# A change to a kernel

A Trainium2 kernel in raw Bass. Each change is traced through the code before it is run; then its result is given, and at the end why.

## The inputs

From the reference program:

~~~python
D_MODEL = 2048
BATCH = 1
SEQ = 512
DEPTH = 1
CHUNK = 64
SSM_WIDTH = D_MODEL // 2
SSM_GROUP = 16
N_SSM_GROUPS = SSM_WIDTH // SSM_GROUP
SSM_STATE = 64
DT_MIN = 1e-3
DT_MAX = 1e-1
HEAD_DIM = 64
N_HEADS = (D_MODEL // 2) // HEAD_DIM
N_KV_HEADS = max(1, N_HEADS // 8)
Q_PER_KV = N_HEADS // N_KV_HEADS
ATTN_WIDTH = N_HEADS * HEAD_DIM
KV_WIDTH = N_KV_HEADS * HEAD_DIM
WINDOW = 128
WINDOW_CHUNKS = WINDOW // CHUNK
KEY_BLOCK = WINDOW_CHUNKS * CHUNK
D_FF = -(-8 * D_MODEL // (3 * 256)) * 256
OFF_U = 0
OFF_Q = OFF_U + SSM_WIDTH
OFF_K = OFF_Q + ATTN_WIDTH
OFF_V = OFF_K + KV_WIDTH
OFF_GA = OFF_V + KV_WIDTH
OFF_GB = OFF_GA + D_MODEL
IN_WIDTH = OFF_GB + D_MODEL
RMS_EPS = 1e-6
NEG_INF = -1e30
kernel_name = 'hybrid_s5_swa_sink_chunk_encoder'
_drawn_inputs = setup_inputs
def setup_inputs(seed: int = 0) -> dict:
    key = jax.random.key(seed)
    ks = jax.random.split(key, 24)
    f32 = jnp.float32
    def nrm(k, shape, scale):
        return jax.random.normal(k, shape, f32) * scale
    nl, g, p, c = DEPTH, N_SSM_GROUPS, SSM_STATE, SSM_GROUP
    n_idx = jnp.arange(p, dtype=f32)
    return {
        'x': nrm(ks[0], (BATCH, SEQ, D_MODEL), 1.0),
        'norm1_g': 1.0 + nrm(ks[1], (nl, D_MODEL), 0.01),
        'w_in': nrm(ks[2], (nl, D_MODEL, IN_WIDTH), D_MODEL ** -0.5),
        'lam_re': -0.5 + nrm(ks[3], (nl, g, p), 0.01),
        'lam_im': math.pi * n_idx + nrm(ks[4], (nl, g, p), 0.01),
        'log_dt': jax.random.uniform(ks[5], (nl, g), f32, math.log(DT_MIN), math.log(DT_MAX)),
        'b_re': nrm(ks[6], (nl, g, p, c), c ** -0.5),
        'b_im': nrm(ks[7], (nl, g, p, c), c ** -0.5),
        'c_re': nrm(ks[8], (nl, g, c, p), p ** -0.5),
        'c_im': nrm(ks[9], (nl, g, c, p), p ** -0.5),
        'd_skip': nrm(ks[10], (nl, g, c), 1.0),
        'w_glu': nrm(ks[11], (nl, SSM_WIDTH, SSM_WIDTH), SSM_WIDTH ** -0.5),
        'b_glu': nrm(ks[12], (nl, SSM_WIDTH), 0.01),
        'sinks': nrm(ks[13], (nl, N_HEADS), 1.0),
        'w_a': nrm(ks[14], (nl, SSM_WIDTH, D_MODEL), SSM_WIDTH ** -0.5),
        'w_b': nrm(ks[15], (nl, ATTN_WIDTH, D_MODEL), ATTN_WIDTH ** -0.5),
        'w_o': nrm(ks[16], (nl, D_MODEL, D_MODEL), D_MODEL ** -0.5),
        'norm2_g': 1.0 + nrm(ks[17], (nl, D_MODEL), 0.01),
        'w_gate': nrm(ks[18], (nl, D_MODEL, D_FF), D_MODEL ** -0.5),
        'w_up': nrm(ks[19], (nl, D_MODEL, D_FF), D_MODEL ** -0.5),
        'w_down': nrm(ks[20], (nl, D_FF, D_MODEL), D_FF ** -0.5),
        'normf_g': 1.0 + nrm(ks[21], (D_MODEL,), 0.01),
    }
def setup_inputs(seed=0):
    import zlib
    import numpy as np
    out = dict(_drawn_inputs(seed))
    spreads = {}
    factors = {'norm1_g': 8.0,
     'lam_re': 64.0,
     'b_re': 2.934,
     'b_im': 2.974,
     'c_re': 2.954,
     'c_im': 2.958,
     'b_glu': 60.434,
     'sinks': 3.484,
     'norm2_g': 31.38,
     'normf_g': 30.548}
    for name, (base, spread) in spreads.items():
        noise = np.random.default_rng([zlib.crc32(name.encode()), seed]).standard_normal(out[name].shape)
        drawn = base * np.exp(spread * noise) if base else spread * noise
        out[name] = __import__('jax').numpy.asarray(drawn.astype(out[name].dtype))
    for name, factor in factors.items():
        out[name] = (out[name] * factor).astype(out[name].dtype)
    return out
~~~

## The kernel

This version passes the check below. Parts that the changes do not touch are left out, as marked.

~~~python
import math
from contextlib import ExitStack
import numpy as np
import concourse.bass as bass
from concourse import mybir
F32 = mybir.dt.float32
F32R = mybir.dt.float32r
ACT = mybir.ActivationFunctionType
ALU = mybir.AluOpType
AX = mybir.AxisListType
P = 128
D = 2048
T = 512
TT = T // P
KT = D // P
HALF = 1024
HT = HALF // P
IN_W = 6400
OFF_Q, OFF_K, OFF_V, OFF_GATE = 1024, 2048, 2176, 2304
DFF = 5632
UNIT = KT * P
NG, GC, NS = 64, 16, 64
L = 8
M = T // L
GP = NG // 2
GB = 8
SCAN = 7
NBLK = GP // GB
NCH, CH = 8, 64
CH_Y, CH_Z = 2, 6
PAIRS, HD = 8, 64
KEYS = 128
FB, FT = 4, 11
DK = [4, 4, 3]
NB = D // 512
EPS = 1e-6
NEG = -1e30
GELU_C = math.sqrt(2.0 / math.pi)
ROUND = 1.5 * 2.0 ** 23
TWO_PI = [6.28125, 0.0019340515136718750, 1.2556659146e-6]
KPAD = 7 * GC + L * GC
U_KV = 16
U_GATE = 18
U_GLU = 50
U_AB = 54
U_O = 70
U_FF = 86
FB_UNITS = 2 * FT + NB * len(DK)
U_END = U_FF + FB * FB_UNITS
class Chain:
    def __init__(self, eng, sem):
        self.eng, self.sem, self.base, self.n, self.saved = eng, sem, 0, 0, []
    def count(self, ins):
        ins.then_inc(self.sem, 1)
        self.n += 1
    def __call__(self, ins):
        self.count(ins)
        self.eng.wait_ge(self.sem, self.base + self.n)
    def enter(self, j, per):
        self.saved.append(self.base + self.n)
        self.base, self.n = self.saved[-1] + j * per, 0
    def leave(self, times, per):
        assert self.n == per, (self.n, per)
        self.base, self.n = self.saved.pop() + times * per, 0
def build(nc, x, norm1_g, w_in, lam_re, lam_im, log_dt, b_re, b_im, c_re, c_im, d_skip, w_glu, b_glu,
# ... lines 66 to 68 left out
    with ctx:
        base = -(-nc.sbuf_base // 32) * 32
        end = nc.sbuf_usable_end
        def at(name, shape, kb, dt=F32):
            off = base + int(kb * 1024)
            assert off + 4 * int(np.prod(shape[1:])) <= end, name
            return nc.alloc_sbuf_tensor_at(name, shape, dt, offset=off)
        def sem(name):
            return ctx.enter_context(nc.semaphore(name))
# ... lines 78 to 85 left out
        stat = at("stat", [P, 4, TT], 112.71875)
# ... lines 87 to 93 left out
        ssq_p = at("ssq_p", [P, 2, TT], 113)
        a8 = at("a8", [P, 2, 2, GP], 113.5)
        A = 114
        xt = at("xt", [P, TT, D], A)
# ... lines 98 to 153 left out
        bank = [ctx.enter_context(nc.psum_tensor(f"bank{i}", [P, 512], F32)) for i in range(8)]
# ... lines 155 to 157 left out
        units_done = sem("units_done")
# ... lines 159 to 163 left out
        ssq_ready, var_ready = sem("ssq_ready"), sem("var_ready")
        root_ready, rstd_ready = sem("root_ready"), sem("rstd_ready")
        xa_ready = sem("xa_ready")
        xn_ready = sem("xn_ready")
# ... lines 168 to 194 left out
        xres_here, normf_here = sem("xres_here"), sem("normf_here")
# ... lines 196 to 202 left out
        def k_rows(w):
            return w[0].rearrange("(k p) n -> p k n", p=P)
# ... lines 205 to 208 left out
        def slot(tile, p, width):
            return tile[:, p, :].rearrange("p (k n) -> p k n", n=width)
        def arrived(q, p):
            return 16 * q + 16
        block = ctx.enter_context(nc.Block())
        def apart(eng):
            eng.wait_ge(vec_ready, 1)
        @block.sync
        def _(sp):
# ... lines 218 to 221 left out
            for t in range(TT):
                sp.dma_start(xt[:, t, :], x_v[:, t, :]).then_inc(x_here[t], 16)
            def load(u, p, src, dst, first=False):
                if not first:
                    sp.wait_ge(lo_ready, u - 1)
                sp.dma_start(dst, src).then_inc(raw_here[p], 16)
            def load_in(b, first=False):
                cols = [b * P, b * P + NBLK * P, b * (2 * P) + OFF_Q, b * (2 * P) + (OFF_Q + P)]
                for i, c in enumerate(cols):
                    load(4 * b + i, i % 2, win_v[:, :, bass.ds(c, P)], slot(raw, i % 2, P), first=first and i < 2)
# ... lines 232 to 235 left out
            load(U_KV + 1, 1, win_v[:, :, OFF_V:OFF_V + P], slot(raw, 1, P))
            def load_gates(n, y=None, first=False):
                for i in range(4):
                    load(4 * n + (U_GATE + i), i % 2, win_v[:, :, bass.ds(n * (4 * P) + (OFF_GATE + i * P), P)],
# ... lines 240 to 283 left out
        def _(pool):
# ... lines 285 to 297 left out
            def times(dst, n, xs, ys):
                def part(x0, r):
                    return powers[:, x0:x0 + n, r, :]
                def one(r):
                    return powers[:, ys:ys + 1, r, :].to_broadcast([P, n, GP])
                t = p_tmp[:, 0:n, :]
                own(v.tensor_tensor(t, part(xs, 1), one(1), ALU.mult))
                own(v.tensor_tensor(part(dst, 0), part(xs, 0), one(0), ALU.mult))
                own(v.tensor_tensor(part(dst, 0), part(dst, 0), t, ALU.subtract))
                own(v.tensor_tensor(t, part(xs, 1), one(0), ALU.mult))
                own(v.tensor_tensor(part(dst, 1), part(xs, 0), one(1), ALU.mult))
                own(v.tensor_tensor(part(dst, 1), part(dst, 1), t, ALU.add))
            times(2, 1, 1, 1)
            times(3, 2, 1, 2)
# ... lines 312 to 326 left out
            own(v.tensor_tensor(b_sb[:, 0], b_sb[:, 0], t1, ALU.subtract))
            v.tensor_tensor(b_sb[:, 1], b_sb[:, 1], t0, ALU.add).then_inc(b_scaled, 1)
            pool.memset(k_row[:, :, 0:7 * GC], 0.0).then_inc(krow_zero, 1)
            with pool.Fori(0, NBLK) as b:
# ... lines 331 to 334 left out
                pool.wait_ge(u_stored, 32 * b + 32)
                pool.wait_ge(units_done, 4 * b + 3)
                apart(pool)
                for r in range(L):
# ... lines 339 to 350 left out
            def copy(dst, src):
                shape = [P] + [int(n) for n in dst.shape[1:]]
                return pool.tensor_tensor(dst, src, sc_one[:, :, :, :].to_broadcast(shape), ALU.mult)
            own(pool.memset(sc_one[:, :, :, :], 1.0))
            own(copy(sc_w[:, 0:1], state[:, 0:1]))
            with pool.Fori(0, (M - 1) // SCAN) as m:
# ... lines 357 to 359 left out
                for i in range(SCAN):
                    prev, cur = sc_w[:, i], sc_w[:, i + 1]
                    own(pool.tensor_tensor(sc_t[:, :], prev.unsqueeze(1).to_broadcast([P, 2, 2, GP]), a8[:, :],
                                           ALU.mult))
                    own(pool.tensor_tensor(cur, cur, sc_t[:, 0], ALU.add))
                    own(pool.tensor_tensor(cur, cur, sc_t[:, 1, ::-1, :], ALU.add))
                own.count(copy(sc_w[:, 0:1], sc_w[:, SCAN:]))
                own(copy(state[:, bass.ds(m * SCAN + 1, SCAN)], sc_w[:, 1:]))
                own.leave((M - 1) // SCAN, 3 * SCAN + 3)
            own(pool.memset(st_c[:, :, :, 0:1], 0.0))
            with pool.Fori(0, NBLK) as b:
                pool.wait_ge(units_done, 4 * b + (2 + U_GATE + 4 * CH_Y))
                apart(pool)
                for r in range(2):
                    pool.tensor_copy(st_c[:, r, :, 1:M],
                                     state[:, 0:M - 1, r, bass.ds(b * GB, GB)].rearrange("p m g -> p g m")
                                     ).then_inc(st_staged, 1)
                pool.wait_ge(y_stored, 128 * b + 128)
            pool.wait_ge(zz_ready, HT)
            for i in range(2):
                pool.wait_ge(gate_st[i], 16 * 16)
            for i in range(2):
                for e in range(2):
                    pool.dma_start(gate_in[:, i, e, :], gate_s[16 * e + i]).then_inc(gin_here[i], 16)
            with pool.Fori(1, 8) as j:
                for i in range(2):
                    pool.wait_ge(mrg_ready, 2 * j + i - 1)
                    apart(pool)
                    for e in range(2):
                        pool.dma_start(gate_in[:, i, e, :], gate_s[2 * j + (16 * e + i)]).then_inc(gin_here[i], 16)
            pool.wait_ge(units_done, 2 + U_O)
            for t in range(TT):
                pool.dma_start(x1[:, t, :], x_v[:, t, :]).then_inc(xres_here, 16)
            pool.wait_ge(mlo_ready, KT)
            pool.dma_start(normf[:, :], normf_g.partition_broadcast(P)).then_inc(normf_here, 16)
            pool.wait_ge(normf_here, 16)
            for n in range(NB):
                cols = slice(512 * n, 512 * n + 512)
                for t in range(TT):
                    pool.wait_ge(tok_free, 4 + NB * TT * FB + TT * n + t + 1)
                    pool.tensor_tensor(xg[:, t, cols], x1[:, t, cols], normf[:, cols], ALU.mult
                                       ).then_inc(by_g_ready, 1)
        @block.scalar
        def _(act):
            run = nc.scalar.activation
            def hi(q, p, here, n=UNIT):
                act.wait_ge(raw_here[p], here)
                act.wait_ge(units_done, 2 * q + (p + 1))
                run(w_hi[:, p, 0:n], raw[:, p, 0:n], ACT.Copy).then_inc(hi_ready, 1)
            def unit_done(q, p):
                act.wait_ge(units_done, 2 * q + (p + 3))
            def square(src, t, cols, scratch, sums):
                run(scratch, src[:, t, cols], ACT.Square, accum_out=sums[:, t:t + 1]).then_inc(ssq_ready, 1)
            def early_squares(c, src, scratch):
                for t in range(TT):
                    act.wait_ge(tok_free, 4 + NB * TT * (FB if c == 2 else 0) + TT * (NB - 2) + t + 1)
                    square(src, t, slice(0, D - 512), scratch[:, t, 0:D - 512], ssq_p[:, 0])
            def norm_tile(c, t, dst, done):
                act.wait_ge(var_ready, TT * c + t + 1)
                run(stat[:, 2, t:t + 1], stat[:, 1, t:t + 1], ACT.Sqrt).then_inc(root_ready, 1)
                act.wait_ge(rstd_ready, TT * c + t + 1)
                src = x1 if c == 1 else dst
                run(dst[:, t, HALF:], src[:, t, HALF:], ACT.Copy, scale=stat[:, 3, t:t + 1]).then_inc(done, 1)
            def transposed(c, g0, q, here):
                for k in range(KT):
                    act.wait_ge(tr_done, c * KT + k + 1)
                    run(act_hi[:, k, :], bank[1 + k % 7][:, :], ACT.Copy, scale=vec_t[:, g0 + k:g0 + k + 1]
                        ).then_inc(nhi_ready, 1)
                    if k == KT // 2:
                        hi(q, 1, here)
            scratch = act_lo[:, :, :].rearrange("p (t k) n -> p t (k n)", t=TT)
            act.dma_start(ident[:, :], ident_c[:, :]).then_inc(ident_here, 16)
            for r0, v, n in ((0, norm1_g[0], KT), (16, norm2_g[0], KT),
                             (32, d_skip[0].rearrange("g c -> (g c)"), HT), (40, b_glu[0], HT)):
                act.dma_start(vec_raw[r0:r0 + n, :], v.rearrange("(k p) -> k p", p=P)).then_inc(const_here, 16)
            act.dma_start(sink_raw[:, :], sinks[0].partition_broadcast(P)).then_inc(const_here, 16)
            act.wait_ge(dt_here, 48)
            run(dt_r[:, :], dt_r[:, :], ACT.Exp).then_inc(dt_exp, 1)
            act.wait_ge(mag_arg, 1)
            run(lam[:, 2], lam[:, 2], ACT.Exp).then_inc(mag_ready, 1)
            act.wait_ge(ang_ready, 1)
            run(lam[:, 5], lam[:, 4], ACT.Sin, scale=0.5)
            run(lam[:, 6], lam[:, 4], ACT.Sin).then_inc(sin_ready, 1)
            for t in range(TT):
                act.wait_ge(x_here[t], 16)
                square(xt, t, slice(0, D), scratch[:, t], stat[:, 0])
                norm_tile(0, t, xt, xn_ready)
            hi(0, 0, arrived(0, 0))
            act.wait_ge(vec_ready, 1)
            run(b_half[:, :], vec_t[:, 40:48], ACT.Copy, scale=0.5).then_inc(read_out, 2)
            transposed(0, 0, 0, arrived(0, 1))
            def mixer_inputs(b, first):
                def step(i):
                    if not (first and i == 0):
                        hi(2 * b + (i + 1) // 2, (i + 1) % 2, arrived(2 * b + (i + 1) // 2, 0))
                    unit_done(2 * b + i // 2, i % 2)
                for i in range(2):
                    step(i)
                    if first and i == 0:
                        for e in (2, 3, 0, 1):
                            act.wait_ge(par_t, 2 + (e + 2) % 4)
                            run((b_sb if e < 2 else c_sb)[:, e % 2].rearrange("p g c -> p c g"),
                                bank[2 + e][:, :].rearrange("p (c g) -> p c g", g=GP), ACT.Copy).then_inc(par_out, 1)
                    run(u_p[:, i].rearrange("p s m -> p m s"), bank[i][:, :].rearrange("p (m s) -> p m s", s=L),
                        ACT.Copy).then_inc(read_out, 1)
                step(2)
                run(q_t[:, 2 * b, :], bank[0][:, :], ACT.Copy).then_inc(read_out, 1)
                for e in range(4):
                    act.wait_ge(bint_done, 4 * b + (e + 1))
                    run(bin_t[:, e // 2, 4 * (e % 2):4 * (e % 2) + 4, :],
                        bank[2 + e][:, :].rearrange("p (g w) -> p g w", w=P), ACT.Copy).then_inc(bint_ready, 1)
                act.wait_ge(k_done, b + 1)
                if first:
                    act.wait_ge(krow_zero, 1)
                else:
                    act.wait_ge(tab_stored, 48 * b)
                for e in range(2):
                    run(k_row[:, 4 * e:4 * e + 4, 7 * GC:], bank[6 + e][0:GP, :].rearrange("p (g w) -> p g w", w=P),
                        ACT.Copy).then_inc(krow_ready, 1)
                step(3)
                run(q_t[:, 2 * b + 1, :], bank[1][:, :], ACT.Copy).then_inc(read_out, 1)
                act.wait_ge(x_done, b + 1)
                for r in range(2):
                    run(state[:, :, r, bass.ds(b * GB, GB)].rearrange("p m g -> p g m"),
                        bank[2 + r][:, :].rearrange("p (g m) -> p g m", m=M), ACT.Copy).then_inc(state_in, 1)
            mixer_inputs(0, True)
            with act.Fori(1, NBLK) as b:
# ... lines 487 to 489 left out
            act.wait_ge(pads, 1)
            run(k_pad[0:64, 0, CH:], bank[0][0:64, :], ACT.Copy).then_inc(kv_ev, 1)
            run(k_pad[64:P, 1, CH:], bank[0][64:P, :], ACT.Copy).then_inc(read_out, 1)
            act.wait_ge(kv_ev, 1)
            act.wait_ge(read_out, U_KV + 3)
# ... lines 495 to 498 left out
            unit_done(8, 1)
            run(v_t[:, CH:], bank[1][:, :], ACT.Copy).then_inc(read_out, 1)
            def load_y(t):
                h, b = t // NBLK, t % NBLK
                if t == 0:
                    act.wait_ge(y_stored, 16 * L * NBLK)
                elif t >= 2:
                    act.wait_ge(zz_ready, t - 1)
                for dst, src in ((y_in, y_s), (u_in, u_s)):
                    act.dma_start(dst[:, t % 2, :], src[b, h * P:(h + 1) * P].rearrange("c t m -> c (t m)")
                                  ).then_inc(yin_here[t % 2], 16)
            def z_hi(tiles):
                for n in tiles:
                    act.wait_ge(zz_ready, n + 1)
                    run(act_hi[:, n, :], zz[:, n, :], ACT.Copy, scale=0.5).then_inc(zhi_ready, 1)
            def gates(n, first=False, y=None, z=None):
                q0 = 2 * n + U_GATE // 2
                def gate(i):
                    hi(q0 + (i + 1) // 2, (i + 1) % 2, arrived(q0 + (i + 1) // 2, 0))
                    if z is not None:
                        if z + i == 0:
                            load_y(0)
# ... lines 521 to 525 left out
                    if not (first and i < 2):
                        act.wait_ge(gate_st[i % 2], 32 * n + 16 * (i // 2))
                    run(gate_o[:, i % 2, :], bank[i % 2][:, :], ACT.Tanh, scale=0.5).then_inc(read_out, 1)
                    act.wait_ge(read_out, 4 * n + (U_GATE + i + 3))
                    act.dma_start(gate_s[4 * n + i], gate_o[:, i % 2, :]).then_inc(gate_st[i % 2], 16)
                    if z is not None:
                        act.wait_ge(y_arg, z + i + 1)
                        run(g_v[:, i % 2, :], g_v[:, i % 2, :], ACT.Tanh, scale=GELU_C).then_inc(y_tanh, 1)
                gate(0)
                act.wait_ge(scores_done, n + 1)
                run(v_c[:, :], bank[6][:, 0:P], ACT.Copy).then_inc(vc_ready, 1)
                act.wait_ge(neg_ready, n + 1)
                for j in range(PAIRS):
# ... lines 539 to 556 left out
            def y_part(b, h):
                act.wait_ge(y_done, 2 * b + (h + 1))
                run(y_sb[:, h], bank[7][:, :].rearrange("p (g m) -> p g m", m=M), ACT.Copy).then_inc(y_ev, 1)
            gates(0, first=True)
            with act.Fori(1, CH_Y) as n:
# ... lines 562 to 569 left out
            for e in range(2):
                run(yb_hi[:, 4 * e:4 * e + 4, :], q_t[:, 4 * e:4 * e + 4, :], ACT.Copy).then_inc(ybhi_ready, 1)
            for i in range(2):
                act.wait_ge(gate_st[i], 16 * 16)
            for i in range(4):
# ... lines 575 to 578 left out
                for e in range(2):
# ... lines 580 to 582 left out
                    run(g_v[:, e, :], bank[2 * e + i % 2][:, :], ACT.Tanh, scale=0.5, bias=b_half[:, n:n + 1]
                        ).then_inc(read_out if e else glu_t, 1)
                for e in range(2):
                    n = 2 * i + e
                    act.wait_ge(glu_m, n + 1)
                    run(ya_hi[:, n, :], g_v[:, e, :], ACT.Copy, scale=0.25).then_inc(yahi_ready, 1)
            def merge(j, last=False):
                q = U_AB // 2 + j
                for i in range(2):
                    if i == 0:
                        hi(q, 1, 32 * j + (arrived(U_AB // 2, 1) + 16))
                    elif last:
                        hi(q + 1, 0, arrived(q + 1, 0) + 128)
                    else:
                        hi(q + 1, 0, 32 * j + (arrived(U_AB // 2, 0) + 48))
                    act.wait_ge(mrg_ready, 2 * j + (i + 1))
                    run(act_hi[:, 2 * j + i, :], mrg[:, i, :], ACT.Copy, scale=0.5).then_inc(mhi_ready, 1)
            with act.Fori(0, 7) as j:
                merge(j)
            merge(7, last=True)
            def here(q):
                return 16 * q + (16 + 128)
            def out_block(n, last=False):
                for i in range(4):
                    q = 2 * n + (U_O + i + 1) // 2
                    hi(q, (i + 1) % 2, here(q))
                    if last and i == 2:
                        early_squares(1, x1, xn)
# ... lines 611 to 613 left out
            for t in range(TT):
                act.wait_ge(tok_free, 4 + (NB - 1) * TT + t + 1)
                square(x1, t, slice(D - 512, D), xn[:, t, D - 512:], ssq_p[:, 1])
                norm_tile(1, t, xn, xn_ready)
            transposed(1, KT, U_FF // 2, here(U_FF // 2))
            def ff_block(f, first=False, last=False):
                q0 = f * (FB_UNITS // 2) + U_FF // 2
                def tiles(j, first=False):
                    if not first:
                        hi(q0 + j, 1, here(q0 + j))
                    unit_done(q0 + j, 0)
                    run(ff_t[:, :], bank[0][:, :], ACT.Tanh, scale=0.5).then_inc(ff_tanh, 1)
                    hi(q0 + j + 1, 0, here(q0 + j + 1))
                    act.wait_ge(up_read, f * FT + j + 2)
                    run(m_hi[:, j, :], ff_m[:, :], ACT.Copy, scale=0.5).then_inc(ffhi_ready, 1)
                if first:
                    tiles(0, first=True)
                with act.Fori(1 if first else 0, FT) as j:
                    tiles(j)
                def down(n, very_last=False):
                    for u in range(6):
                        if not (very_last and u == 5):
                            q = q0 + FT + 3 * n + (u + 1) // 2
                            full = u % 3 != 1
                            hi(q, (u + 1) % 2, here(q), UNIT if full else DK[2] * 512)
                        if very_last and u == 2:
                            early_squares(2, x1, scratch)
                if last:
                    down(0)
                    down(1, True)
                else:
                    with act.Fori(0, 2) as n:
                        down(n)
            ff_block(0, first=True)
            with act.Fori(1, FB - 1) as f:
                ff_block(f)
            ff_block(FB - 1, last=True)
            for t in range(TT):
                act.wait_ge(tok_free, 4 + NB * TT * (FB + 1) - TT + t + 1)
                square(x1, t, slice(D - 512, D), scratch[:, t, D - 512:], ssq_p[:, 1])
                norm_tile(2, t, xg, out_ready)
                act.wait_ge(out_ready, 2 * t + 2)
                act.dma_start(out_v[:, t, :], xg[:, t, :]).then_inc(out_st, 16)
        @block.vector
        def _(dve):
            v = nc.vector
            own = Chain(dve, dve_own)
            def lo(u, p, n=UNIT):
                dve.wait_ge(hi_ready, u + 1)
                v.tensor_tensor(w_lo[:, p, 0:n], raw[:, p, 0:n], w_hi[:, p, 0:n].bitcast(F32), ALU.subtract
                                ).then_inc(lo_ready, 1)
            def transposed(c, g0, u):
                for k in range(KT):
                    dve.wait_ge(nhi_ready, c * KT + k + 1)
                    v.scalar_tensor_tensor(act_lo[:, k, :], bank[1 + k % 7][:, :], vec_t[:, g0 + k:g0 + k + 1],
                                           act_hi[:, k, :].bitcast(F32), ALU.mult, ALU.subtract
                                           ).then_inc(nlo_ready, 1)
                    if k == KT // 2:
                        lo(u, 1)
            def norm_tile(c, t, dst, done):
                if c == 0:
                    dve.wait_ge(ssq_ready, t + 1)
                else:
                    dve.wait_ge(ssq_ready, TT * 2 * c + t + 1)
                    own(v.tensor_tensor(stat[:, 0, t:t + 1], ssq_p[:, 0, t:t + 1], ssq_p[:, 1, t:t + 1], ALU.add))
                v.tensor_scalar(stat[:, 1, t:t + 1], stat[:, 0, t:t + 1], 1.0 / D, EPS, ALU.mult, ALU.add
                                ).then_inc(var_ready, 1)
                dve.wait_ge(root_ready, TT * c + t + 1)
                if c == 2:
                    dve.wait_ge(by_g_ready, NB * TT - TT + t + 1)
                v.reciprocal(stat[:, 3, t:t + 1], stat[:, 2, t:t + 1]).then_inc(rstd_ready, 1)
                dve.wait_ge(rstd_ready, TT * c + t + 1)
                src = x1 if c == 1 else dst
                v.tensor_scalar(dst[:, t, 0:HALF], src[:, t, 0:HALF], stat[:, 3, t:t + 1], None, ALU.mult
                                ).then_inc(done, 1)
            dve.wait_ge(dt_here, 48)
            dve.wait_ge(dt_exp, 1)
            for h in range(2):
                v.tensor_scalar(lam[:, 3, h], lam[:, 1, h], dt_r[:, h:h + 1], None, ALU.mult)
            for h in range(2):
                ins = v.tensor_scalar(lam[:, 2, h], lam[:, 0, h], dt_r[:, h:h + 1], None, ALU.mult)
            ins.then_inc(mag_arg, 1)
            dve.wait_ge(mag_arg, 1)
            own(v.tensor_scalar(lam[:, 4], lam[:, 3], 1.0 / (2.0 * math.pi), ROUND, ALU.mult, ALU.add))
            own(v.tensor_scalar(lam[:, 7], lam[:, 4], -ROUND, None, ALU.add))
            for part in TWO_PI:
                own(v.scalar_tensor_tensor(lam[:, 3], lam[:, 7], -part, lam[:, 3], ALU.mult, ALU.add))
            v.tensor_scalar(lam[:, 4], lam[:, 3], 3.1415925, -3.1415925, ALU.min, ALU.max).then_inc(ang_ready, 1)
            dve.wait_ge(sin_ready, 1)
            dve.wait_ge(mag_ready, 1)
            own(v.tensor_tensor(lam[:, 7], lam[:, 5], lam[:, 5], ALU.mult))
            own(v.tensor_scalar(lam[:, 7], lam[:, 7], -2.0, 1.0, ALU.mult, ALU.add))
            own(v.tensor_tensor(lam[:, 8], lam[:, 2], lam[:, 7], ALU.mult))
            own(v.tensor_tensor(lam[:, 9], lam[:, 2], lam[:, 6], ALU.mult))
            own(v.tensor_scalar(lam[:, 3], lam[:, 8], -1.0, None, ALU.add))
            own(v.tensor_tensor(lam[:, 4], lam[:, 0], lam[:, 0], ALU.mult))
            own(v.tensor_tensor(lam[:, 5], lam[:, 1], lam[:, 1], ALU.mult))
            own(v.tensor_tensor(lam[:, 4], lam[:, 4], lam[:, 5], ALU.add))
            own(v.reciprocal(lam[:, 12], lam[:, 4]))
            for out_, (i0, i1), (i2, i3), op in ((10, (3, 0), (9, 1), ALU.add), (11, (9, 0), (3, 1), ALU.subtract)):
                own(v.tensor_tensor(lam[:, 5], lam[:, i0], lam[:, i1], ALU.mult))
                own(v.tensor_tensor(lam[:, 6], lam[:, i2], lam[:, i3], ALU.mult))
                own(v.tensor_tensor(lam[:, 7], lam[:, 5], lam[:, 6], op))
                ins = v.tensor_tensor(lam[:, out_], lam[:, 7], lam[:, 12], ALU.mult)
                if out_ == 10:
                    own(ins)
            ins.then_inc(af_ready, 1)
            dve.wait_ge(par_t, 1)
            v.tensor_copy(ab_f[:, :, :], bank[0][:, 0:4 * GP].rearrange("p (k g) -> p k g", g=GP)).then_inc(par_out, 1)
            for t in range(TT):
                norm_tile(0, t, xt, xa_ready)
            lo(0, 0)
            dve.wait_ge(units_done, 2)
            v.tensor_copy(vec_t[:, :], bank[7][:, 0:48]).then_inc(vec_ready, 1)
            dve.wait_ge(const_here, 80)
            for e in range(2):
                v.tensor_copy(sink[64 * e:64 * e + 64, :], sink_raw[64 * e:64 * e + 64, e::2])
            dve.wait_ge(vec_ready, 1)
            transposed(0, 0, 1)
            own(v.memset(bb_pad[:, :, :, :], 0.0))
            def tables(b, first):
                def blk(tile, r):
                    return tile[:, r, bass.ds(b * GB, GB), :]
                def pw(r, l0, n):
                    return powers[:, l0:l0 + n, r, bass.ds(b * GB, GB)].rearrange("p l g -> p g l")
                def product(out_, a, ar, pr, n, l0):
                    shape = [P, GB, n, GC]
                    return v.tensor_tensor(out_, blk(a, ar).unsqueeze(2).to_broadcast(shape),
                                           pw(pr, l0, n).unsqueeze(3).to_broadcast(shape), ALU.mult)
                if not first:
                    lo(4 * b + 1, 1)
                if first:
                    dve.wait_ge(par_out, 5)
                    dve.wait_ge(powers_ready, 1)
                else:
                    dve.wait_ge(k_done, b)
                    dve.wait_ge(tab_stored, 48 * b)
                    apart(dve)
                ct = tmp[:, :].rearrange("p (g l c) -> p g l c", l=L + 1, c=GC)
                own(product(ct, c_sb, 1, 1, L + 1, 0))
                own(product(cout[:, 0], c_sb, 0, 0, L + 1, 0))
# ... lines 755 to 773 left out
                own(product(b_in[:, 1], b_sb, 0, 1, L, 0))
                v.tensor_tensor(b_in[:, 1], b_in[:, 1], bt, ALU.add).then_inc(tab_b, 1)
                lo(4 * b + 3, 1)
                lo(4 * b + 4, 0)
# ... lines 778 to 782 left out
            lo(U_KV + 1, 1)
            dve.wait_ge(units_done, 2 + U_KV)
            dve.wait_ge(tab_stored, 16 * 3 * NBLK)
            v.memset(v_t[:, 0:CH], 0.0)
# ... lines 787 to 791 left out
            def gelu_arg(t):
                i = t % 2
                dve.wait_ge(yin_here[i], 32 * (t // 2 + 1))
                own(v.scalar_tensor_tensor(y_in[:, i, :], u_in[:, i, :], vec_t[:, 32 + t:33 + t], y_in[:, i, :],
                                           ALU.mult, ALU.add))
                own(v.tensor_tensor(g_v[:, i, :], y_in[:, i, :], y_in[:, i, :], ALU.mult))
                own(v.tensor_scalar(g_v[:, i, :], g_v[:, i, :], 0.044715, 1.0, ALU.mult, ALU.add))
                v.tensor_tensor(g_v[:, i, :], g_v[:, i, :], y_in[:, i, :], ALU.mult).then_inc(y_arg, 1)
            def gelu(t):
                i = t % 2
                dve.wait_ge(y_tanh, t + 1)
                v.scalar_tensor_tensor(zz[:, t, :].rearrange("p (m t) -> p t m", t=L),
                                       g_v[:, i, :].rearrange("p (t m) -> p t m", t=L), 1.0,
                                       y_in[:, i, :].rearrange("p (t m) -> p t m", t=L), ALU.add, ALU.mult
                                       ).then_inc(zz_ready, 1)
            def z_lo(tiles):
                for n in tiles:
                    dve.wait_ge(zhi_ready, n + 1)
                    v.scalar_tensor_tensor(act_lo[:, n, :], zz[:, n, :], 0.5, act_hi[:, n, :].bitcast(F32),
                                           ALU.mult, ALU.subtract).then_inc(zlo_ready, 1)
            def attend(n, first=False, z=None):
                u0 = 4 * n + U_GATE
                def lo_gelu(i):
                    lo(u0 + i + 1, (i + 1) % 2)
                    if z is not None:
                        if i > 0:
                            gelu(z + i - 1)
                        gelu_arg(z + i)
# ... lines 820 to 824 left out
                for e in range(2):
                    own(v.tensor_tensor(score[:, 4 * e:4 * e + 4, :],
                                        bank[2 + e][:, :].rearrange("p (j w) -> p j w", w=KEYS),
                                        bias[:, 4 * e:4 * e + 4, :], ALU.add))
                if first:
                    own(v.memset(score[:, :, 0:CH], NEG))
                own(v.tensor_reduce(row_max[:, :], score[:, :, :], AX.X, ALU.max))
                own(v.tensor_tensor(row_max[:, :], row_max[:, :], sink[:, :], ALU.max))
                own(v.tensor_tensor(sink_e[:, :], sink[:, :], row_max[:, :], ALU.subtract))
                v.tensor_scalar(neg_max[:, :], row_max[:, :], -1.0, None, ALU.mult).then_inc(neg_ready, 1)
                lo_gelu(1)
                dve.wait_ge(exps, n + 1)
                own(v.tensor_tensor(den[:, :], den[:, :], sink_e[:, :], ALU.add))
                own(v.reciprocal(den[:, :], den[:, :]))
                v.tensor_tensor(prob[:, :, :], prob[:, :, :], den[:, :].unsqueeze(2).to_broadcast([P, PAIRS, KEYS]),
                                ALU.mult).then_inc(prob_ready, 1)
# ... lines 841 to 845 left out
                v.tensor_scalar(q_t[:, :, bass.ds(n * CH, CH)], bank[6][:, :].rearrange("p (j w) -> p j w", w=CH),
                                1.0, None, ALU.mult).then_inc(yb_ready, 1)
                if z is not None:
                    gelu(z + 3)
            attend(0, True)
# ... lines 851 to 865 left out
            for i in range(4):
# ... lines 867 to 869 left out
                for e in range(2):
                    n = 2 * i + e
                    if e == 0:
                        dve.wait_ge(glu_t, i + 1)
                    else:
                        dve.wait_ge(read_out, u + 3)
                    v.scalar_tensor_tensor(g_v[:, e, :], g_v[:, e, :], 1.0, zz[:, n, :], ALU.add, ALU.mult
                                           ).then_inc(glu_m, 1)
                for e in range(2):
                    n = 2 * i + e
                    dve.wait_ge(yahi_ready, n + 1)
                    v.scalar_tensor_tensor(ya_lo[:, n, :], g_v[:, e, :], 0.25, ya_hi[:, n, :].bitcast(F32),
                                           ALU.mult, ALU.subtract).then_inc(yalo_ready, 1)
            v.memset(stat[:, 2, :], 0.0).then_inc(tok_free, TT)
            with dve.Fori(0, 8) as j:
                own.enter(j, 2)
                for i in range(2):
                    u = 2 * j + (U_AB + i)
                    lo(u + 1, (i + 1) % 2)
                    dve.wait_ge(gin_here[i], 32 * j + 32)
                    dve.wait_ge(units_done, u + 3)
                    own(v.scalar_tensor_tensor(mrg[:, i, :], gate_in[:, i, 0, :], 1.0, bank[i][:, :],
                                               ALU.add, ALU.mult))
                    v.scalar_tensor_tensor(gate_in[:, i, 1, :], gate_in[:, i, 1, :], 1.0, bank[2 + i][:, :],
                                           ALU.add, ALU.mult).then_inc(read_out, 1)
                    dve.wait_ge(read_out, u + 3)
                    v.tensor_tensor(mrg[:, i, :], mrg[:, i, :], gate_in[:, i, 1, :], ALU.add).then_inc(mrg_ready, 1)
                    dve.wait_ge(mhi_ready, 2 * j + (i + 1))
                    v.scalar_tensor_tensor(act_lo[:, 2 * j + i, :], mrg[:, i, :], 0.5,
                                           act_hi[:, 2 * j + i, :].bitcast(F32), ALU.mult, ALU.subtract
                                           ).then_inc(mlo_ready, 1)
                own.leave(8, 2)
            def add_tile(t, n, w, done):
                if t < TT - 1:
                    dve.wait_ge(tok_done, 3 * done + (t + 1))
                else:
                    dve.wait_ge(units_done, w)
                cols = bass.ds(n * 512, 512)
                v.tensor_tensor(x1[:, t, cols], x1[:, t, cols], bank[4 + t][:, :], ALU.add).then_inc(tok_free, 1)
            def add_up(n, w, done):
                for t in range(TT):
                    add_tile(t, n, w, done)
            dve.wait_ge(xres_here, 16 * TT)
            def out_split(n):
                for i in range(4):
                    lo(4 * n + (U_O + i + 1), (i + 1) % 2)
            with dve.Fori(0, NB - 1) as n:
                out_split(n)
                add_up(n, 4 * n + (U_O + 4 + 2), n)
            n = NB - 1
            out_split(n)
            for t in range(TT):
                add_tile(t, n, 4 * n + U_O + 4 + 2, n)
                norm_tile(1, t, xn, xa_ready)
            transposed(1, KT, U_FF + 1)
            v.memset(stat[:, 0, :], 0.0).then_inc(ff_read, 1)
            v.memset(stat[:, 1, :], 0.0).then_inc(up_read, 1)
            def ff_block(f, first=False, last=False):
                u0 = f * FB_UNITS + U_FF
                def tiles(j, first=False):
                    t = f * FT + j
                    if not first:
                        lo(2 * j + u0 + 1, 1)
                    dve.wait_ge(ff_tanh, t + 1)
                    v.scalar_tensor_tensor(ff_m[:, :], ff_t[:, :], 1.0, bank[0][:, :], ALU.add, ALU.mult
                                           ).then_inc(ff_read, 1)
                    lo(2 * j + u0 + 2, 0)
                    dve.wait_ge(units_done, 2 * j + u0 + 4)
                    dve.wait_ge(ff_read, t + 2)
                    v.tensor_tensor(ff_m[:, :], ff_m[:, :], bank[1][:, :], ALU.mult).then_inc(up_read, 1)
                    dve.wait_ge(up_read, t + 2)
                    dve.wait_ge(ffhi_ready, t + 1)
                    v.scalar_tensor_tensor(m_lo[:, j, :], ff_m[:, :], 0.5, m_hi[:, j, :].bitcast(F32),
                                           ALU.mult, ALU.subtract).then_inc(fflo_ready, 1)
                    dve.wait_ge(fflo_ready, t + 1)
                if first:
                    tiles(0, first=True)
                with dve.Fori(1 if first else 0, FT) as j:
                    tiles(j)
                def down(n, very_last=False):
                    for i in range(2):
                        for e in range(3):
                            x_ = 3 * i + e
                            if not (very_last and x_ == 5):
                                lo(6 * n + (x_ + 1) + u0 + 2 * FT, (x_ + 1) % 2, DK[2] * 512 if e == 1 else UNIT)
                        c = 2 * n + i
                        w, done = 6 * n + (3 * i + 3 + 2) + u0 + 2 * FT, f * NB + 2 * n + (i + NB)
                        if very_last and i == 1:
                            for t in range(TT):
                                add_tile(t, c, w, done)
                                norm_tile(2, t, xg, out_ready)
                        else:
                            add_up(c, w, done)
                if last:
                    down(0)
                    down(1, True)
                else:
                    with dve.Fori(0, 2) as n:
                        down(n)
# ... lines 969 to 973 left out
        def _(pe):
            mm = nc.tensor.matmul
            def three(out_, a_hi, a_lo, b_hi, b_lo, first, last):
                mm(out_, a_hi, b_hi, start=first, stop=False)
                mm(out_, a_hi, b_lo, start=False, stop=False)
                return mm(out_, a_lo, b_hi, start=False, stop=last)
            def unit_here(u):
                pe.wait_ge(lo_ready, u + 1)
            def tile_unit(u, p, out_):
                unit_here(u)
                for k in range(KT):
                    ins = three(out_, slot(w_hi, p, P)[:, k], slot(w_lo, p, P)[:, k], act_hi[:, k], act_lo[:, k],
                                k == 0, k == KT - 1)
                ins.then_inc(units_done, 1)
            def in_unit(u, p):
                pe.wait_ge(read_out, u + 1)
                tile_unit(u, p, bank[p][:, :])
            def transpose(src, t, k):
                return nc.tensor.transpose(bank[1 + k % 7][:, t * P:(t + 1) * P], src[:, t, k * P:(k + 1) * P],
                                           ident[:, :])
            def norm_and_unit(src, c, u):
                for ks in ((range(7),), (range(3), range(3, 7)))[c]:
                    if ks[0] == 3:
                        pe.wait_ge(tok_free, TT + NB * TT)
                    for t in range(TT):
                        pe.wait_ge(xa_ready, TT * c + t + 1)
                        for k in ks:
                            ins = transpose(src, t, k)
                            if t == TT - 1:
                                ins.then_inc(tr_done, 1)
                for k in range(KT):
# ... lines 1005 to 1009 left out
                    if k == 1:
                        pe.wait_ge(xn_ready, TT * (c + 1))
                    if 1 <= k <= KT - 7:
                        for t in range(TT):
                            tr = transpose(src, t, k + 6)
                        tr.then_inc(tr_done, 1)
                ins.then_inc(units_done, 1)
            pe.wait_ge(ident_here, 16)
            pe.wait_ge(af_ready, 1)
# ... lines 1019 to 1022 left out
            pe.wait_ge(const_here, 80)
            nc.tensor.transpose(bank[7][:, 0:48], vec_raw[:, :], ident[0:48, 0:48]).then_inc(units_done, 2)
            pe.wait_ge(vec_ready, 1)
            pe.wait_ge(par_out, 1)
# ... lines 1027 to 1065 left out
            in_unit(U_KV + 1, 1)
            def gates(n, y=None):
                u0 = 4 * n + U_GATE
                in_unit(u0, 0)
# ... lines 1070 to 1116 left out
            for i in range(4):
# ... lines 1118 to 1120 left out
                for k in range(HT):
                    if i == 0:
                        pe.wait_ge(zlo_ready, k + 1)
                    for e in range(2):
                        cols = slice(e * P, (e + 1) * P)
                        ins = three(bank[2 * e + p][:, :], slot(w_hi, p, 256)[:, k, cols],
                                    slot(w_lo, p, 256)[:, k, cols], act_hi[:, k], act_lo[:, k], k == 0, k == HT - 1)
                ins.then_inc(units_done, 1)
            pe.wait_ge(yblo_ready, 2)
            with pe.Fori(0, 8) as j:
                for i in range(2):
# ... lines 1132 to 1134 left out
                    for e, (a_hi, a_lo) in ((1, (yb_hi, yb_lo)), (0, (ya_hi, ya_lo))):
                        if e == 0:
                            pe.wait_ge(yalo_ready, HT)
                        for k in range(HT):
                            ins = three(bank[2 * e + i][:, :], slot(w_hi, i, P)[:, HT * e + k],
                                        slot(w_lo, i, P)[:, HT * e + k], a_hi[:, k], a_lo[:, k], k == 0, k == HT - 1)
                    ins.then_inc(units_done, 1)
            def tok_unit(u, p, kt0, kn, s_hi, s_lo, first, last, w):
                unit_here(u)
                for t in range(TT):
# ... lines 1145 to 1151 left out
                    if t == TT - 1:
                        ins.then_inc(units_done, 1)
                    elif last:
                        ins.then_inc(tok_done, 1)
# ... lines 1156 to 1160 left out
            def ff_tiles(f, j, first=False):
                u0 = f * FB_UNITS + U_FF
                if not first:
                    pe.wait_ge(ff_read, f * FT + j + 1)
                    tile_unit(2 * j + u0, 0, bank[0][:, :])
                pe.wait_ge(up_read, f * FT + j + 1)
                tile_unit(2 * j + u0 + 1, 1, bank[1][:, :])
            def ff_down(f):
                u0 = f * FB_UNITS + U_FF
                with pe.Fori(0, 2) as n:
                    for i in range(2):
                        for e in range(3):
                            x_ = 3 * i + e
                            pe.wait_ge(fflo_ready, f * FT + min(4 * e + 4, FT))
                            tok_unit(6 * n + x_ + u0 + 2 * FT, x_ % 2, 4 * e, DK[e], m_hi, m_lo, e == 0, e == 2,
                                     TT * NB + f * (TT * NB) + n * (2 * TT) + i * TT)
# ... lines 1177 to 1184 left out
_INS = ["x", "norm1_g", "w_in", "lam_re", "lam_im", "log_dt", "b_re", "b_im", "c_re", "c_im", "d_skip", "w_glu",
        "b_glu", "sinks", "w_a", "w_b", "w_o", "norm2_g", "w_gate", "w_up", "w_down", "normf_g"]
def alibi():
    dist = np.abs(np.arange(CH)[:, None] + (KEYS - CH) - np.arange(KEYS)[None, :]).astype(np.float32)
    heads = 2 * PAIRS
    slopes = (2.0 ** (-8.0 * np.arange(1, heads + 1) / heads)).astype(np.float32)
    b = -(slopes.reshape(PAIRS, 2)[:, :, None, None] * dist)
    return np.ascontiguousarray(b.transpose(1, 2, 0, 3).reshape(P, PAIRS, KEYS), dtype=np.float32)
def kernel(**inputs):
# ... lines 1194 to 1199 left out
    args = [nc.dram_tensor(n, a.shape, F32, kind="ExternalInput").ap() for n, a in arrays.items()]
    for n, shape in (("u_s", (NBLK, 2 * P, L, M)), ("cout_s", (NBLK, P, 2, GB, P)),
                     ("kp_s", (NBLK, GC, 2, GB, KPAD)), ("y_s", (NBLK, 2 * P, L, M)), ("gate_s", (32, P, T))):
        args.append(nc.dram_tensor(n, shape, F32).ap())
    args.append(nc.dram_tensor("out", (1, T, D), F32, kind="ExternalOutput").ap())
# ... lines 1205 to 1208 left out
~~~

## The check

Each version is built for the chip and then run in the instruction-level simulator with its race detector on. The run must end, and the outputs must be finite and agree with the reference within bounds. A version can fail by a data race, a semaphore race, a deadlock, NaN or inf, wrong values, a read of memory that it has not written, or a refusal by the build. The simulator fills memory that was never written with NaN and refuses most reads of bytes that still belong to an earlier tile.

## Change 1, to the kernel above

~~~diff
--- before.py
+++ after.py
@@ -387,8 +387,8 @@
                     apart(pool)
                     for e in range(2):
                         pool.dma_start(gate_in[:, i, e, :], gate_s[2 * j + (16 * e + i)]).then_inc(gin_here[i], 16)
-            pool.wait_ge(units_done, 2 + U_O)
             for t in range(TT):
+                pool.wait_ge(units_done, 2 + U_O + t)
                 pool.dma_start(x1[:, t, :], x_v[:, t, :]).then_inc(xres_here, 16)
             pool.wait_ge(mlo_ready, KT)
             pool.dma_start(normf[:, :], normf_g.partition_broadcast(P)).then_inc(normf_here, 16)
@@ -443,7 +443,11 @@
             for t in range(TT):
                 act.wait_ge(x_here[t], 16)
                 square(xt, t, slice(0, D), scratch[:, t], stat[:, 0])
-                norm_tile(0, t, xt, xn_ready)
+            act.wait_ge(var_ready, TT)
+            run(stat[:, 2, :], stat[:, 1, :], ACT.Sqrt).then_inc(root_ready, TT)
+            act.wait_ge(rstd_ready, TT)
+            for t in (2, 3):
+                run(xt[:, t, HALF:], xt[:, t, HALF:], ACT.Copy, scale=stat[:, 3, t:t + 1]).then_inc(xn_ready, 1)
             hi(0, 0, arrived(0, 0))
             act.wait_ge(vec_ready, 1)
             run(b_half[:, :], vec_t[:, 40:48], ACT.Copy, scale=0.5).then_inc(read_out, 2)
@@ -671,11 +675,8 @@
                     if k == KT // 2:
                         lo(u, 1)
             def norm_tile(c, t, dst, done):
-                if c == 0:
-                    dve.wait_ge(ssq_ready, t + 1)
-                else:
-                    dve.wait_ge(ssq_ready, TT * 2 * c + t + 1)
-                    own(v.tensor_tensor(stat[:, 0, t:t + 1], ssq_p[:, 0, t:t + 1], ssq_p[:, 1, t:t + 1], ALU.add))
+                dve.wait_ge(ssq_ready, TT * 2 * c + t + 1)
+                own(v.tensor_tensor(stat[:, 0, t:t + 1], ssq_p[:, 0, t:t + 1], ssq_p[:, 1, t:t + 1], ALU.add))
                 v.tensor_scalar(stat[:, 1, t:t + 1], stat[:, 0, t:t + 1], 1.0 / D, EPS, ALU.mult, ALU.add
                                 ).then_inc(var_ready, 1)
                 dve.wait_ge(root_ready, TT * c + t + 1)
@@ -720,8 +721,17 @@
             ins.then_inc(af_ready, 1)
             dve.wait_ge(par_t, 1)
             v.tensor_copy(ab_f[:, :, :], bank[0][:, 0:4 * GP].rearrange("p (k g) -> p k g", g=GP)).then_inc(par_out, 1)
+            dve.wait_ge(ssq_ready, TT)
+            v.tensor_scalar(stat[:, 1, :], stat[:, 0, :], 1.0 / D, EPS, ALU.mult, ALU.add).then_inc(var_ready, TT)
+            dve.wait_ge(root_ready, TT)
+            v.reciprocal(stat[:, 3, :], stat[:, 2, :]).then_inc(rstd_ready, TT)
+            dve.wait_ge(rstd_ready, TT)
             for t in range(TT):
-                norm_tile(0, t, xt, xa_ready)
+                v.tensor_scalar(xt[:, t, 0:HALF], xt[:, t, 0:HALF], stat[:, 3, t:t + 1], None, ALU.mult
+                                ).then_inc(xa_ready, 1)
+            for t in (0, 1):
+                v.tensor_scalar(xt[:, t, HALF:], xt[:, t, HALF:], stat[:, 3, t:t + 1], None, ALU.mult
+                                ).then_inc(xn_ready, 1)
             lo(0, 0)
             dve.wait_ge(units_done, 2)
             v.tensor_copy(vec_t[:, :], bank[7][:, 0:48]).then_inc(vec_ready, 1)
~~~

### Trace

1. The diff, hunk by hunk.
   - Pool: one `pool.wait_ge(units_done, 2 + U_O)` ahead of the four residual loads becomes `pool.wait_ge(units_done, 2 + U_O + t)` ahead of each. Touches `units_done`, `x1`, `xres_here`.
   - ACT, first norm: four squares, then one Sqrt over `stat[:, 2, :]` with `root_ready` +4, then Copies of the upper half for t = 2, 3 with `xn_ready` +1 each.
   - DVE `norm_tile`: the `c == 0` arm goes.
   - DVE, first norm: one batched variance (`var_ready` +4), one reciprocal (`rstd_ready` +4), four lower-half scalings (`xa_ready`), and two upper-half scalings for t = 0, 1 (`xn_ready`).

2. What does `units_done` count? PE adds 2 with the `vec_raw` transpose (`.then_inc(units_done, 2)`), and each unit adds 1. DVE waits `units_done, u + 3` before it reads unit u. So value 72 = 2 + U_O means units 0 to 69 are done, 73 means unit 70 is done, 74 unit 71, 75 unit 72. Only the first value matches the wait that was there before.

3. Pool trips, with these numbers:
   - t = 0 waits 72, the last merge unit. The load of `x1[:, 0]` goes out under the old condition.
   - t = 1 waits 73, unit 70, the first `w_o` unit.
   - t = 2 waits 74, unit 71.
   - t = 3 waits 75, unit 72.

   The question is whether units 70, 71 and 72 can finish while these loads are outstanding.

4. Unit 70. PE's `tok_unit` opens with `unit_here(u)`, which is `pe.wait_ge(lo_ready, u + 1)`, so 71 for unit 70. In the DVE merge loop at j = 7, i = 1, u = 2*7 + 54 + 1 = 69 and `lo(u + 1, ...)` makes lo of unit 70. `lo_ready` stands at 71 after it, since each `lo` adds one and the units run from 0. That unit is released before the residual is needed, and the `tok_free` seed of TT comes from the memset ahead of the loop. If the omitted part of `tok_unit` adds nothing new, `units_done` reaches 73 and t = 1 goes out.

5. Unit 71. It needs `lo_ready` >= 72. The only source is `lo(4 * n + (U_O + i + 1), ...)` in `out_split` at n = 0, i = 0, which is `lo(71, 1)`. On DVE the printed order after the merge loop is `dve.wait_ge(xres_here, 16 * TT)`, the definition of `out_split`, then the `Fori` that calls it. So `lo(71)` is not issued until `xres_here` >= 64.

6. Who raises `xres_here`? Only Pool's four loads, 16 each. With t = 0 and t = 1 landed it stands at 32. The third load is behind `units_done` >= 74, which needs unit 71, which needs `lo_ready` 72, which needs DVE past `xres_here` 64. The cycle is Pool, PE, DVE, Pool, and it does not depend on timing. Could ACT break it? ACT supplies `hi_ready` but never increments `lo_ready` or `xres_here`. SP's loads of later units wait on `lo_ready` themselves. Nothing printed opens the ring, so every schedule stops here.

7. Does anything in the first norm fail earlier? Statistics first. `square` writes `stat[:, 0, t]` and adds to `ssq_ready`. DVE waits for 4, reads all four columns, writes `stat[:, 1, :]` and adds 4 to `var_ready`. ACT waits for 4, writes row 2 and adds 4 to `root_ready`. DVE waits for 4, takes the reciprocal into row 3, and both engines wait `rstd_ready` 4 before using it. The Trainium skill says a DVE result that the next DVE op reads as its per-partition scalar is stale with no semaphore between the two; here `dve.wait_ge(rstd_ready, TT)` stands between the write and the scalings.

8. The halves of `xt`. All four squares, which read whole rows, have completed before `ssq_ready` is 4, so no in-place scaling overlaps a square. DVE writes columns 0:1024 of every t and columns 1024: of t = 0, 1; ACT writes columns 1024: of t = 2, 3. The ranges are disjoint and cover the tile once. The DMA arrivals are covered for DVE through ACT's `x_here` waits and `ssq_ready`.

9. PE's reads of `xt`. The first seven k end at column 896 and wait `xa_ready` up to t + 1, raised in t order by DVE alone. The remaining transposes come after `pe.wait_ge(xn_ready, TT * (c + 1))` = 4. Two engines contribute to `xn_ready` now, but 2 + 2 = 4 requires every contribution, so no partial set can meet the wait.

10. Later counts. After the first norm `ssq_ready`, `var_ready`, `root_ready`, `rstd_ready`, `xa_ready` and `xn_ready` are all 4, as before. At c = 1 `norm_tile` waits `ssq_ready` 8 + t + 1, which is 4 plus four early squares plus t + 1. The removed `c == 0` arm has no caller left, since remaining calls use c = 1 and 2. The start is also free of a cycle: ACT's squares need only `x_here`, and DVE's preceding `par_t` wait does not depend on them.

11. Operands. Sqrt on a [P, 4] SBUF row, `tensor_scalar` and `reciprocal` on the same width, and fp32 scalars are the forms already present, only wider. An increment of 4 on a compute instruction has the same form as `.then_inc(tok_free, TT)`. This part closes.

12. Weighing. The rewritten first norm holds. The staggered Pool waits ask for units 71 and 72 before the loads that DVE needs in order to split unit 71. That ring is certain, and no earlier fault precedes it. The forecast is a hang with `xres_here` at 32 at most, DVE waiting for 64, PE waiting for `lo_ready` 72 and Pool for `units_done` 74.

Verdict before the run: it deadlocks (chance of passing: 2 in 100).

### Result

The version deadlocked.

~~~text
DeadlockException: Deadlock detected!
simulate(): machine quiescent with 40 timeline(s) still parked — deadlock:
  core 0 I-1014: parked on SemWait { wait: SyncWait { sync_type: semaphore, id: 104, ant_name: Some("units_done"), wait_mode: sem_ge_imm, wait_value: Some(74), wait_reg: None }, receive_overhead_ns: 8 }
  core 0 I-1890: parked on SemWait { wait: SyncWait { sync_type: semaphore, id: 101, ant_name: Some("raw_here1"), wait_mode: sem_ge_reg, wait_value: None, wait_reg: Some("Activation_tmp_1879") }, receive_overhead_ns: 4 }
  core 0 I-3034: parked on SemWait { wait: SyncWait { sync_type: semaphore, id: 187, ant_name: Some("xres_here"), wait_mode: sem_ge_imm, wait_value: Some(64), wait_reg: None }, receive_overhead_ns: 11 }
  core 0 I-5754: parked on SemWait { wait: SyncWait { sync_type: semaphore, id: 103, ant_name: Some("lo_ready"), wait_mode: sem_ge_reg, wait_value: None, wait_reg: Some("PE_tmp_5751") }, receive_overhead_ns: 29 }
  core 0 I-5767: pa
~~~

## Trying a fix

Steps 5 and 6 found this ring: Pool is parked on units_done 74 and DVE on xres_here 64; the lo_ready wait is PE's, its value unprinted. The message is cut. A repair must let lo(71) and lo(72) precede DVE's xres_here wait; moving it keeps the staggered loads.

~~~diff
--- before.py
+++ after.py
@@ -920,5 +920,4 @@
                 for t in range(TT):
                     add_tile(t, n, w, done)
-            dve.wait_ge(xres_here, 16 * TT)
             def out_split(n):
                 for i in range(4):
@@ -926,4 +925,5 @@
             with dve.Fori(0, NB - 1) as n:
                 out_split(n)
+                dve.wait_ge(xres_here, 16 * TT)
                 add_up(n, 4 * n + (U_O + 4 + 2), n)
             n = NB - 1
~~~

The split writes only w_lo and reads raw and w_hi, so lo(71) to lo(74) need no residual; the last needs unit 72 done, which is units_done 75, Pool's last threshold. Every add still follows xres_here 64, and the repeated wait consumes nothing. The risk is that the omitted part of tok_unit ties units 71 or 72 to an add; the tok_free seed of TT makes that unlikely. Chance of passing: 91 in 100.

The patched version passed the check.

The run confirms that the moved wait opens the ring with all four staggered loads kept; the patched version was not run on a chip. It cures the fault and gives up no part of the change. The "must" of the try holds only while the staggered loads are kept: with all four Pool waits back at 72 the ring would be open too. The forecast guessed that the left-out lines of `tok_unit` tie units 71 and 72 to no add, and the pass bears that out. No other printed place needs the same mend. The two edits are one move and were tested together.

## Why change 1 failed

The rule: an engine that waits for a whole group of loads must not, behind that wait, hold work that any load of the group is waiting for. It comes from program order on DVE together with Pool's rising thresholds. Before the change all four loads stood behind 72, a count that is reached when unit 69, the last merge unit, is done, so no load needed anything from `out_split`.

A chip would hang too (not run). The code fixes the cycle, and the Trainium skill's page on debugging hangs names unsatisfiable semaphore waits as a cause.

The trace in hindsight. The forecast of a hang was right, and steps 5 and 6 decided it. Step 4 left the rest of `tok_unit` after `unit_here(u)` open because lines are left out; Pool parked at 74 shows that 73 was reached, so unit 70 did finish. Step 10 says that ACT's squares "need only `x_here`"; in program order they also stand behind ACT's waits for `dt_here`, `mag_arg` and `ang_ready`. DVE raises the last two before its `par_t` wait, so the conclusion holds. That no left-out PE line closes a cycle through `par_t` and the squares is settled by the first run, which got as far as the residual loads. The patched version's pass supports steps 7 to 11 on the rewritten first norm.

To carry over. When one wait ahead of a group of loads becomes a rising wait per load, check for each new value whether the producer of that count needs work that some engine holds behind its wait for the whole group.
